# A change to a kernel

A Trainium2 kernel in Tile for eight cores. Each change is traced through the code before it is run; then its result is given, and at the end why.

## The inputs

From the reference program:

~~~python
D_MODEL = 1024
BATCH = 1
SEQ = 512
DEPTH = 2
MEM_LEN = 256
N_EVEN = (DEPTH + 1) // 2
N_ODD = DEPTH // 2
MIX_WIDTH = D_MODEL
EPS = 1e-6
Q_BLOCK = 128
HGRN_DIM = 128
HGRN_WIDTH = MIX_WIDTH // 2
HGRN_HEADS = HGRN_WIDTH // HGRN_DIM
HGRN_CHUNK = 64
DIFF_WIDTH = MIX_WIDTH - HGRN_WIDTH
DIFF_HEADS = 4
DIFF_V_DIM = DIFF_WIDTH // DIFF_HEADS
DIFF_QK_DIM = DIFF_V_DIM // 2
FOX_WIDTH = MIX_WIDTH // 2
FOX_HEADS = 8
FOX_DIM = FOX_WIDTH // FOX_HEADS
CONV_CH = MIX_WIDTH - FOX_WIDTH
CONV_WIDTH = 31
XATTN_HEADS = 4
XATTN_DIM = D_MODEL // XATTN_HEADS
D_FF = 2816
EVEN_IN = 4 * HGRN_WIDTH + 3 * DIFF_WIDTH
EVEN_SPLITS = [HGRN_WIDTH, 2 * HGRN_WIDTH, 3 * HGRN_WIDTH, 4 * HGRN_WIDTH,
               4 * HGRN_WIDTH + DIFF_WIDTH, 4 * HGRN_WIDTH + 2 * DIFF_WIDTH]
ODD_IN = 3 * FOX_WIDTH + FOX_HEADS + 2 * CONV_CH
ODD_SPLITS = [FOX_WIDTH, 2 * FOX_WIDTH, 3 * FOX_WIDTH, 3 * FOX_WIDTH + FOX_HEADS,
              3 * FOX_WIDTH + FOX_HEADS + CONV_CH]
~~~

The reference program's inputs, by name, type and shape, before any split over the cores:

~~~text
x: bfloat16 [1, 512, 1024]
mem: bfloat16 [1, 256, 1024]
ffn_norm_pre: bfloat16 [2, 2, 1024]
ffn_norm_post: bfloat16 [2, 2, 1024]
ffn_w_gate: bfloat16 [2, 2, 1024, 2816]
ffn_w_up: bfloat16 [2, 2, 1024, 2816]
ffn_w_down: bfloat16 [2, 2, 2816, 1024]
mix_norm_pre: bfloat16 [2, 1024]
mix_norm_post: bfloat16 [2, 1024]
even_w_in: bfloat16 [1, 1024, 3584]
even_w_out: bfloat16 [1, 1024, 1024]
hgrn_lb_logits: bfloat16 [1, 512]
hgrn_norm_g: bfloat16 [1, 512]
diff_lambda: bfloat16 [1, 4, 64]
diff_norm_g: bfloat16 [1, 512]
odd_w_in: bfloat16 [1, 1024, 2568]
odd_w_out: bfloat16 [1, 1024, 1024]
fox_f_bias: bfloat16 [1, 8]
conv_w: bfloat16 [1, 31, 512]
conv_b: bfloat16 [1, 512]
conv_ln_g: bfloat16 [1, 512]
conv_ln_b: bfloat16 [1, 512]
xattn_norm_pre: bfloat16 [2, 1024]
xattn_norm_post: bfloat16 [2, 1024]
mem_norm_g: bfloat16 [2, 1024]
xattn_w_q: bfloat16 [2, 1024, 1024]
xattn_w_kv: bfloat16 [2, 1024, 2048]
xattn_w_o: bfloat16 [2, 1024, 1024]
~~~

## The kernel

This version passes the check below. Parts that the changes do not touch are left out, as marked.

~~~python
import math
import numpy as np
import concourse.bass as bass
import concourse.tile as tile
from concourse import mybir
F32 = mybir.dt.float32
BF = mybir.dt.bfloat16
HF = mybir.dt.float16
ACT = mybir.ActivationFunctionType
ALU = mybir.AluOpType
AX = mybir.AxisListType
G8 = [list(range(8))]
# ... lines 13 to 42 left out
def kernel(tc, ins, outs):
    nc = tc.nc
    out = outs[0]
    V, S, P, T, Y = nc.vector, nc.scalar, nc.gpsimd, nc.tensor, nc.sync
    from contextlib import ExitStack
    es = ExitStack()
    with es:
        cst = es.enter_context(tc.tile_pool(name="cst", bufs=1))
# ... lines 51 to 57 left out
        def after(a, b, sync=False):
            cls = mybir.DependencyClass.Sync if sync else mybir.DependencyClass.NoSync
            tc.add_manual_dep(a.ins, b.ins.name, mybir.DependencyInfo(cls, mybir.DependencyReason.DATA), reason="order")
        st = {"act": None, "tab": None, "gate": None, "order": None}
        LE, SI = "natural_log_exp_and_others", "silu_and_others"
        def act_set(name):
            if st["tab"] == name:
                return
            p = S.preload_act_table_set(name)
            if st["act"] is not None:
# ... lines 68 to 70 left out
        def act(name=None, **kw):
# ... lines 72 to 75 left out
            i = S.activation(**kw)
# ... lines 77 to 80 left out
        def hot(t, n, follow):
            for k in range(n):
                i = T.matmul(t, lhsT=ident, rhs=tro[:, 0:256], start=True, stop=True)
                if k == 0:
                    after(i, follow)
        def behind(i):
            if st["order"] is not None:
                after(i, st["order"])
                st["order"] = None
        def pdma(**kw):
            i = P.dma_start(**kw)
            if st["gate"] is not None:
                after(i, st["gate"], True)
            return i
        def ydma(**kw):
            i = Y.dma_start(**kw)
            if st["gate"] is not None:
# ... lines 98 to 105 left out
        S.dma_start(out=cf[:], in_=cdram[:, :])
# ... lines 107 to 194 left out
        def rstd(sq, n, nm, bias=None, keep=None, follow=None, warm=(0, None)):
            ssp = smps(f"ss{nm}")
            hot(ssp[:, 0:256], *warm)
            for c in range(8):
                st["ss"] = T.matmul(ssp[:, 0:32 * n], lhsT=ones[:], rhs=sq[:, :, c, :], start=(c == 0), stop=(c == 7))
                if c == 0 and follow is not None:
                    after(st["ss"], follow)
# ... lines 202 to 205 left out
            kw = {} if bias is None else {"bias": bias[:]}
# ... lines 207 to 216 left out
        def post_norm(y, g, nm, half, h0=0, n=2, out=None, warm=(0, None)):
# ... lines 218 to 224 left out
            V.tensor_tensor(out=hT[:, hs] if out is None else out, in0=hT[:, hs], in1=yg[:, 0:n], op=ALU.add)
        def new_hn(nm):
            return ap.tile([128, 2, 8, 32], HF, name=f"hn{nm}", tag="hn", bufs=2)
        class Raw:
# ... lines 229 to 232 left out
            def prep(self, follow=None):
                self.hg = ap.tile([128, 2, 8, 32], F32, name=f"hgr{self.nm}", tag="ex", bufs=1)
                i = V.tensor_tensor(out=self.hg[:], in0=hT[:], in1=gb(self.g, 2), op=ALU.mult)
                if follow is not None:
                    after(i, follow)
            def start(self, h):
                st["hn"] = V.tensor_tensor(out=self.hn[:, h:h + 1], in0=hT[:, h:h + 1], in1=gb(self.g, 1), op=ALU.mult)
            def exchange(self):
# ... lines 241 to 243 left out
                return tc.collective(replica_groups=G8, shared_outs=[t[:] for t in self.ev] + [self.btc[:]], sems=4)
            def send(self, cc, h):
                self.inc = cc.remote_dma_broadcast_einops(self.ev[h][:], self.hn[:, h], remote_sem=cc.sems[h], repeat="R p c f -> S p R c f")
            def send_b(self, cc, h):
                self.inc = cc.remote_dma_broadcast_einops(self.bt[h], self.b[h], remote_sem=cc.sems[2 + h], repeat="R p f -> S p R f")
            def wait(self, cc, h):
                cc.wait_inc(cc.sems[h], self.inc, acquire=[self.ev[h][:]])
            def wait_b(self, cc, h):
                cc.wait_inc(cc.sems[2 + h], self.inc, acquire=[self.bt[h]])
# ... lines 253 to 279 left out
            def scale(self, h0=0, n=1, bias=None, follow=None):
                hs, nm = slice(h0, h0 + n), f"{self.nm}{h0}"
                sq = self.sqp.pop(h0, None) or self.square(hT[:, hs], f"sqp{nm}", n)
                self.b[h0] = rstd(sq[:, 0:n], n, f"p{nm}", bias=bias, keep=f"b{h0}", follow=follow)
                return self.b[h0]
        class Entry:
            def __init__(self, g, nm):
                self.g, self.nm, self.hn, self.ev = g, nm, new_hn(nm), [None, None]
            def half(self, h):
                pre_norm(self.g, f"{self.nm}{h}", self.hn, h, 1)
                ev = ap.tile([128, 8, 8, 32], HF, name=f"ev{self.nm}{h}", tag=f"ev{h}", bufs=1)
                with tc.collective(replica_groups=G8, shared_outs=[ev[:]], sems=1) as cc:
                    inc = cc.remote_dma_broadcast_einops(ev[:], self.hn[:, h], remote_sem=cc.sems[0], repeat="R p c f -> S p R c f")
                    cc.wait_inc(cc.sems[0], inc, acquire=[ev[:]])
# ... lines 294 to 302 left out
        def columns(ent, follow):
            bp = smps("bcp")
            row = ent.btc[:].rearrange("p r h t -> p (r h t)")
            for b in range(4):
                i = T.matmul(bp[:, b:b + 1], lhsT=row[0:1, b * 128:(b + 1) * 128], rhs=one512[0:1, 0:1], start=True, stop=True)
                if b == 0:
                    after(i, follow)
# ... lines 310 to 320 left out
        def local_mm2(w, rhs, nm, warm=(0, None)):
            st["lm"], res = None, []
            for d in range(2):
                o = mmps(f"lm{nm}{d}")
                if d == 0:
                    hot(o[:, 0:256], *warm)
# ... lines 327 to 334 left out
        def local_mm(w, rhs, nm, n=8, warm=(0, None)):
            st["lm"] = None
            o = mmps(f"lm{nm}")
            hot(o[:, 0:256], *warm)
# ... lines 339 to 345 left out
        def gu(l, j, ev, f, follow=None, warm=0):
# ... lines 347 to 349 left out
            hot(p[:, 0:256], warm, follow)
            for q, w in enumerate((wg, wu)):
                for c in range(8):
                    i = T.matmul(p[0:m, q * 256:(q + 1) * 256], lhsT=w[:, c, f * 128:f * 128 + m], rhs=ev[:, :, c, :],
                                 start=(c == 0), stop=(c == 7))
                    if q == c == 0 and follow is not None:
                        after(i, follow)
# ... lines 357 to 360 left out
        def ffn(l, j, ent, nxt, during=lambda: None, fin=None, then=None, mid=lambda: None, late=lambda: None):
# ... lines 362 to 365 left out
            for h in range(2):
                ev = ent.ev[h]
                for f in range(3):
                    m = 128 if f < 2 else 96
                    if ent.ahead is not None and h == f == 0:
# ... lines 371 to 390 left out
            for h in range(2):
                snd = ap.tile([128, 8, 8, 32], HF, name=f"snd{nm}{h}", tag=f"snd{h}", bufs=1)
                rcv = ap.tile([128, 8, 8, 32], HF, name=f"rcv{nm}{h}", tag=f"rcv{h}", bufs=1)
                for dp in range(4):
# ... lines 395 to 405 left out
                    if dp == 3:
                        ia = S.copy(out=o[:, 0], in_=src[:, 0])
                        iv = V.tensor_copy(out=o[:, 1], in_=pds[1][:].rearrange("p (d r t) -> p d r t", d=2, r=8)[:, 1])
                    elif dp % 2 == 0:
                        ia = S.copy(out=o, in_=src)
                    else:
                        iv = V.tensor_copy(out=o, in_=src)
                    if h == 1 and ia is not None:
# ... lines 414 to 418 left out
                    if h == 0 and ia is not None:
                        after(ia, st["silu"])
                    if h == 0 and iv is not None:
                        after(iv, st["hh"])
                with tc.collective(replica_groups=G8, shared_outs=[rcv[:]], sems=1) as cc:
                    inc = cc.remote_dma_broadcast_einops(rcv[:], snd[:], remote_sem=cc.sems[0], rearrange="R p S c f -> S p R c f")
                    cc.wait_inc(cc.sems[0], inc, acquire=[rcv[:]])
                rcvs.append(rcv)
            def total(h, n=0):
                yps = mmps(f"ys{nm}")
                hot(yps[:, 0:256], n, st["ss"] if h else st["dd"])
# ... lines 430 to 433 left out
            if isinstance(nxt, Raw):
                nxt.prep(st["hh"] if l == j == 0 else st["mark", 0])
                with nxt.exchange() as cc:
# ... lines 437 to 443 left out
                    nxt.scale(0, follow=st["ss"])
# ... lines 445 to 449 left out
                    if callable(then):
# ... lines 451 to 453 left out
                        nxt.scale(1, follow=nxt.ahead[2])
                    else:
                        p = gu(*then, nxt.ev[0], 0, st["ss"], 6)
                        nxt.ahead = (p, st["mk"])
                        nxt.scale(1, follow=st["gul"])
# ... lines 459 to 466 left out
            with tc.collective(replica_groups=G8, shared_outs=[o[:] for o in oas], sems=2) as cc:
# ... lines 468 to 471 left out
                for h in range(2):
                    cc.wait_inc(cc.sems[h], incs[h], acquire=[oas[h][:]])
            for k, o in enumerate(oas):
                for q in range(4):
                    w = (Y, S)[q % 2].dma_start(out=out[0].rearrange("(r h t) (q f) -> h q t r f", r=8, h=2, q=4)[k, q], in_=o[32 * q:32 * q + 32])
# ... lines 477 to 499 left out
            ln = ap.tile([128, 1], F32, name=f"lno{h}", tag="nma", bufs=4)
            act(out=ln[:], in_=co[:], func=ACT.Ln, scale=1.0 / 1024, bias=epsb[:])
            rs = ap.tile([128, 1], F32, name=f"rso{h}", tag="nma", bufs=4)
            act(out=rs[:], in_=ln[:], func=ACT.Exp, scale=-0.5, bias=lnh[:])
            return pt, rs
        def residual_tp():
            pt = mmps("ptr")
            for h in range(2):
                for c in range(8):
                    q, o = c // 2, 256 * h + (c % 2) * 128
                    i = T.matmul(pt[32 * q:32 * q + 32, o:o + 128], lhsT=st["hTh"][:, h, c, :], rhs=identh, start=True, stop=True, tile_position=(0, 32 * q))
                    if h == c == 0:
                        after(i, st["sum"])
            xT = ap.tile([128, 512], F32, name="xT", tag="rse", bufs=1)
            S.copy(out=xT[:], in_=pt[:])
            st["xT"] = xT
        def load_big(dram, nm, tag="wl", bufs=2):
            w = wp.tile([128, 8, 1024], BF, name=f"w{nm}", tag=tag, bufs=bufs)
            for h in range(4):
                ydma(out=w[:, 2 * h:2 * h + 2, :], in_=dram[256 * h:256 * h + 256].rearrange("(c p) f -> p c f", p=128))
            return w
        kvs = {}
        mem = {}
        gM = cst.tile([128, 16], BF, name="gM")
        def mem_prep():
            mt = ap.tile([128, 2, 1024], BF, name="mt", tag="arg", bufs=1)
            ydma(out=mt[:], in_=ins["mem"][0].rearrange("(b p) d -> p b d", p=128))
            VM = cst.tile([16, 128], BF, name="VM")
            ydma(out=VM[:], in_=ins["mem_norm_g"][:, :].rearrange("l (c p) -> (l c) p", p=128))
            mem["mt"], mem["VM"] = mt, VM
        def mem_norm():
            mt = mem["mt"]
            tpg = smps("tpg", (128, 16), BF)
            after(T.transpose(tpg[:], mem["VM"][:], ident[0:16, 0:16]), st["gu", 0])
            V.tensor_copy(out=gM[:], in_=tpg[:])
            ssm = cst.tile([128, 2], F32, name="ssm")
            jnk = ap.tile([128, 1024], BF, name="jnk", tag="hg", bufs=2)
            for b in range(2):
                act(out=jnk[:], in_=mt[:, b, :], func=ACT.Square, accum_out=ssm[:, b:b + 1])
            P.tensor_scalar(out=ssm[:], in0=ssm[:], scalar1=1.0 / 1024, scalar2=EPS, op0=ALU.mult, op1=ALU.add)
            P.tensor_tensor(out=ssm[:], in0=ssm[:], in1=mhalf[:], op=ALU.pow)
            mh = ap.tile([128, 2, 1024], HF, name="mh", tag="ST", bufs=1)
            for b in range(2):
                V.tensor_scalar(out=mh[:, b, :], in0=mt[:, b, :], scalar1=ssm[:, b:b + 1], scalar2=None, op0=ALU.mult)
            mem["h"] = mh
        def mem_tp():
            mem["tp"] = []
            for b in range(2):
                tp = ps.tile([128, 8, 128], HF, name="tpm", tag="mm", bufs=6)
                for c in range(8):
                    i = T.transpose(tp[:, c, :], mem["h"][:, b, c * 128:(c + 1) * 128], identh)
                    if b == c == 0:
                        after(i, st["ss"])
                mem["tp"].append(tp)
        def mem_out():
            mnT = ap.tile([128, 8, 256], HF, name="mnT", tag="mn1", bufs=1)
            for b in range(2):
                i = S.copy(out=mnT[:, :, b * 128:(b + 1) * 128], in_=mem["tp"][b][:])
                for q in st["act"]:
                    after(i, q)
            mem["n"], mem["g"] = mnT, gM
        def load_kv(l):
            w = wp.tile([128, 8, 256], BF, name=f"wkv{l}", tag="wkv", bufs=1)
            ydma(out=w[:, :, 0:128], in_=ins["xattn_w_kv"][l, :, bass.ds(pid * 128, 128)].rearrange("(c p) f -> p c f", p=128))
            ydma(out=w[:, :, 128:256], in_=ins["xattn_w_kv"][l, :, bass.ds(pid * 128 + 1024, 128)].rearrange("(c p) f -> p c f", p=128))
            return w
        def fold(l, w, follow=None):
            wf = ap.tile([128, 8, 256], HF, name=f"wkf{l}", tag=("ST", "snd0")[l], bufs=1)
            i = P.tensor_tensor(out=wf[:], in0=w[:], in1=bc(gM[:, l * 8:l * 8 + 8], 256), op=ALU.mult)
# ... lines 569 to 581 stand in the diff
            kv = ap.tile([128, 512], HF, name=f"kvo{l}", tag=("xq", "kvo1")[l], bufs=1)
            S.copy(out=kv[:], in_=pk[:])
            kvs["own", l] = kv
        def mem_exchange(l):
            kv = kvs["own", l]
            kva = cst.tile([128, 8, 512], HF, name=f"kva{l}")
            with tc.collective(replica_groups=G8, shared_outs=[kva[:]], sems=1) as cc:
                inc = cc.remote_dma_broadcast_einops(kva[:], kv[:], remote_sem=cc.sems[0], repeat="R p f -> S p R f")
                cc.wait_inc(cc.sems[0], inc, acquire=[kva[:]])
            kvs[l] = kva
        def xattn(l, ymix, wq, wo, ent):
            nm = f"x{l}"
            kva = kvs[l]
            q = Raw(gain("xpre", l), ggain("mx", l), nm)
            q.prep(st["pt"])
            q.join(ymix, gain("mpost", l), False, 0, 2, (3, st["le"]))
            hn = q.hn
            fol = st["ss"]
            bq = q.scale(0, 2, lns)
            ent.prep()
            qp = local_mm(wq, lambda k: hn[:, :, k, :], f"q{nm}", warm=(14, fol))
            qT = ap.tile([128, 8, 64], HF, name=f"qT{nm}", tag="xq", bufs=1)
            for c in range(0, 8, 4):
                V.tensor_tensor(out=qT[:, c:c + 4].rearrange("p c (h t) -> p h c t", h=2), in0=qp[:, :, c:c + 4],
                                in1=bq.rearrange("p (h t) -> p h t", h=2).unsqueeze(2).to_broadcast([128, 2, 4, 32]), op=ALU.mult)
            sp = mmps(f"sx{nm}")
            hot(sp[:, 0:256], 6, st["le"])
            for hd in range(4):
                hp, h2 = hd // 2, hd % 2
                for i in range(2):
                    sx = T.matmul(sp[hp * 64:hp * 64 + 64, h2 * 256:(h2 + 1) * 256], lhsT=qT[:, 2 * hd + i, :], rhs=kva[:, 2 * hd + i, 0:256],
                             start=(i == 0), stop=(i == 1))
            nmx = ap.tile([128, 2], F32, name=f"nmx{nm}", tag="nmx", bufs=1)
            for h2 in range(2):
                V.tensor_reduce(out=nmx[:, h2:h2 + 1], in_=sp[:, h2 * 256:(h2 + 1) * 256], axis=AX.X, op=ALU.max, negate=True)
            pe = ap.tile([128, 2, 256], HF, name=f"pe{nm}", tag="xpe", bufs=1)
            rsum = ap.tile([128, 2], F32, name=f"rsum{nm}", tag="xrs", bufs=1)
            for h2 in range(2):
                act(out=pe[:, h2, :], in_=sp[:, h2 * 256:(h2 + 1) * 256], func=ACT.Exp, bias=nmx[:, h2:h2 + 1], accum_out=rsum[:, h2:h2 + 1])
            for h2 in range(2):
# ... lines 622 to 628 stand in the diff
            pT = ap.tile([128, 4, 128], HF, name=f"pT{nm}", tag="xpT", bufs=1)
            V.tensor_copy(out=pT[:], in_=tp[:])
            for hd in range(4):
                hp, h2 = hd // 2, hd % 2
                for i in range(2):
                    c = 2 * hd + i
                    for sc in range(2):
                        ox = T.matmul(op[:, c * 64:(c + 1) * 64], lhsT=kva[:, c, 256 + sc * 128:256 + sc * 128 + 128],
                                 rhs=pT[:, h2 * 2 + sc, hp * 64:hp * 64 + 64], start=(sc == 0), stop=(sc == 1))
            oT = ap.tile([128, 8, 64], HF, name=f"oT{nm}", tag="xo", bufs=1)
            V.tensor_copy(out=oT[:, 0:4], in_=op[:, 0:256].rearrange("p (c t) -> p c t", c=4))
            S.copy(out=oT[:, 4:8], in_=op[:, 256:512].rearrange("p (c t) -> p c t", c=4))
            yp = local_mm(wo, lambda k: oT[:, k, :], f"o{nm}", warm=(5, ox))
            with ent.exchange() as cc:
                for h in range(2):
                    ent.join(yp[:, h:h + 1], gain("xpost", l), False, h, 1, (3, st["ss"] if h else st["le"]))
                    ent.send(cc, h)
                ent.wait(cc, 0)
                fol = st["ss"]
                ent.scale(0)
                ent.send_b(cc, 0)
                p = gu(l, 1, ent.ev[0], 0, fol, 14)
                ent.ahead = (p, st["mk"])
                ent.scale(1, follow=st["gul"])
                ent.wait(cc, 1)
                ent.wait_b(cc, 0)
                ent.send_b(cc, 1)
                ent.wait_b(cc, 1)
        def scores(qTt, kTt, nm, rows, follow=None, blocks=(3, 2, 1, 0)):
            sps = {}
            for b in blocks:
                n = (b + 1) * 128
                sps[b] = mmps(f"sa{nm}")
                i = T.matmul(sps[b][:, 0:n], lhsT=qTt[0:rows, b * 128:(b + 1) * 128], rhs=kTt[0:rows, 0:n], start=True, stop=False)
                if follow is not None:
                    after(i, follow)
                st["sc"] = T.matmul(sps[b][:, n - 128:n], lhsT=ident, rhs=negm, start=False, stop=True)
            return sps
        def attention(qTt, kTt, nm, o, vt, rows=67, bias=None, fill=lambda b: None, sps=None):
            PT = ap.tile([128, 4, 512], HF, name=f"PT{nm}", tag="PT", bufs=1)
            order = (3, 2, 1, 0)
            nms = {}
            sps = sps or scores(qTt, kTt, nm, rows)
            for b in order:
                n = (b + 1) * 128
                sp = sps[b]
                nmx = ap.tile([128, 1], F32, name=f"nma{nm}", tag="nma", bufs=4)
                if bias is None:
                    after(V.tensor_reduce(out=nmx[:], in_=sp[:, 0:n], axis=AX.X, op=ALU.max, negate=True), st["la"])
                else:
                    V.tensor_tensor_reduce(out=sp[:, 0:n], in0=sp[:, 0:n], in1=bias[:, 0:n], scale=1.0, scalar=-3.0e38,
                                           op0=ALU.add, op1=ALU.max, accum_out=nmx[:])
                    V.tensor_scalar(out=nmx[:], in0=nmx[:], scalar1=-1.0, scalar2=None, op0=ALU.mult)
                nms[b] = nmx
            fill(4)
            for b in order:
                n = (b + 1) * 128
                pe = ap.tile([128, 512], HF, name=f"pea{nm}", tag="pea", bufs=2)
                rsum = ap.tile([128, 1], F32, name=f"rsa{nm}", tag="rsa", bufs=2)
                act(out=pe[:, 0:n], in_=sps[b][:, 0:n], func=ACT.Exp, bias=nms[b][:], accum_out=rsum[:])
                V.reciprocal(out=rsum[:], in_=rsum[:])
                V.tensor_scalar(out=pe[:, 0:n], in0=pe[:, 0:n], scalar1=rsum[:], scalar2=None, op0=ALU.mult)
                fill(b)
                tp = smps(f"tpa{nm}", (128, 4, 128), HF)
# ... lines 693 to 696 left out
                for j in range(b + 1):
                    st["od"] = T.matmul(o[:, ob], lhsT=vt(j), rhs=PT[:, j, ob], start=(j == 0), stop=(j == b))
# ... lines 699 to 701 left out
        def load_even():
# ... lines 703 to 712 left out
            L["kv"] = load_kv(0)
# ... lines 714 to 726 left out
        def even_first(ent):
            pqf, pqk = mmps("pqf"), mmps("pqk")
            return ((pqf, pqk),) + even_proj(ent, 0, pqf, pqk, L["ev"])
        def even_mixer(ent, w, wo):
# ... lines 731 to 744 left out
            L["kv1"] = load_kv(1)
# ... lines 746 to 759 left out
            after(V.tensor_tensor(out=o3, in0=o3, in1=ent.bt[1], op=ALU.mult), i)
            sd = ap.tile([128, 256], F32, name="sd", tag="sd", bufs=1)
            act(out=sd[:], in_=zz[:], func=ACT.Ln, bias=1.0)
            fg = ap.tile([128, 256], F32, name="fg", tag="fg", bufs=1)
            fgi = act(out=fg[:], in_=sd[:], func=ACT.Exp, scale=-1.0)
            kh = ap.tile([128, 256], HF, name="kh", tag="hh01", bufs=1)
            khi = V.tensor_tensor(out=kh[:], in0=zz[:], in1=fg[:], op=ALU.mult)
            after(bfill(), khi)
            cs = ap.tile([128, 256], F32, name="cs", tag="yp", bufs=1)
            V.tensor_tensor_scan(out=cs[:], data0=one256[:], data1=sd[:], initial=0.0, op0=ALU.mult, op1=ALU.add)
            qd = ap.tile([128, 512], HF, name="qd", tag="qatt", bufs=1)
            tk = lambda t: t.rearrange("p (r h t) -> p r h t", r=8, h=2)
            hm = lambda t: t.rearrange("p (h r t) -> p r h t", h=2, r=8)
            after(act(out=tk(qd[0:64, :]), in_=hm(pqk[0:64, :]), func=ACT.Copy, scale=0.125), fgi)
            S.copy(out=tk(kd[0:64, :]), in_=hm(pqk[64:128, :]))
            P.memset(qd[64:67, :], 1.0)
            lv = [128, 64, 32, 16]
            arg = ap.tile([128, 4, 256], F32, name="arg", tag="arg", bufs=1)
            for li, h in enumerate(lv):
                nb = 256 // (2 * h)
                c4 = cs[:].rearrange("p (b x) -> p b x", x=2 * h)
                a4 = arg[:, li, :].rearrange("p (b x) -> p b x", x=2 * h)
                bd = c4[:, :, h - 1:h].to_broadcast([128, nb, h])
                E = V if li < 2 else P
                E.tensor_tensor(out=a4[:, :, 0:h], in0=c4[:, :, 0:h], in1=bd, op=ALU.subtract)
                E.tensor_tensor(out=a4[:, :, h:2 * h], in0=bd, in1=c4[:, :, h:2 * h], op=ALU.subtract)
            la = ap.tile([128, 256], F32, name="la", tag="fg", bufs=1)
            c16 = cs[:].rearrange("p (b x) -> p b x", x=16)
            st["la"] = V.tensor_tensor(out=la[:].rearrange("p (b x) -> p b x", x=16), in0=c16, in1=c16[:, :, 7:8].to_broadcast([128, 16, 16]), op=ALU.subtract)
            lk = ap.tile([128, 256], BF, name="lk", tag="hh10", bufs=1)
            lq = ap.tile([128, 256], BF, name="lq", tag="hh11", bufs=1)
            act(out=lk[:], in_=la[:], func=ACT.Exp)
            act(out=lq[:], in_=la[:], func=ACT.Exp, scale=-1.0)
            V.tensor_tensor(out=lk[:], in0=lk[:], in1=kh[:], op=ALU.mult)
            V.tensor_tensor(out=lq[:], in0=lq[:], in1=qh[:], op=ALU.mult)
            nce = ap.tile([128, 1], F32, name="nce")
            V.tensor_scalar(out=nce[0:64, :], in0=cs[0:64, 255:256], scalar1=-1.0, scalar2=None, op0=ALU.mult)
            kx = ap.tile([128, 256], HF, name="kx", tag="hh02", bufs=1)
            qx = ap.tile([128, 256], HF, name="qx", tag="hh12", bufs=1)
            act(out=kx[0:64, :], in_=cs[0:64, :], func=ACT.Exp, bias=nce[0:64, :])
            act(out=qx[0:64, :], in_=cs[64:128, :], func=ACT.Exp, scale=-1.0)
            st["kx"] = V.tensor_tensor(out=kx[0:64, :], in0=kx[0:64, :], in1=kh[0:64, :], op=ALU.mult)
            V.tensor_tensor(out=tok4(qx[0:64, :]), in0=tok4(qx[0:64, :]), in1=tok(pqf[0:64, :], 1), op=ALU.mult)
            vt = ap.tile([128, 4, 256], HF, name="vt", tag="vt", bufs=1)
            ST = ap.tile([128, 4, 512], HF, name="ST", tag="ST", bufs=1)
            snd = ap.tile([128, 8, 2, 64], HF, name="sndm", tag="sndm", bufs=1)
            A, B = [None, None], [None, None]
            def values(b0):
                pv = mmps("pvt")
                for b in (b0, b0 + 1):
                    for c in range(8):
                        st["od"] = T.matmul(pv[:, (b - b0) * 256:(b - b0 + 1) * 256], lhsT=evc[:, c, b * 128:(b + 1) * 128], rhs=w[:, c, 256:512],
                                            start=(c == 0), stop=(c == 7))
                        if b == b0 and c == 0:
                            after(st["od"], mk)
                pv2 = pv[:].rearrange("p (b v) -> p b v", b=2)
                for q in range(2):
                    st["vt"] = act(out=vt[:, b0 + q, :], in_=pv2[:, q], func=ACT.Copy, scale=bcol[:, b0 + q:b0 + q + 1])
            def values2():
                values(2)
                gp = smps("gp")
                for c in range(4):
                    for k in range(8):
                        i = T.matmul(gp[:, c * 64:(c + 1) * 64], lhsT=wgt[:, k, c * 128:(c + 1) * 128], rhs=hn[:, :, k, :], start=(k == 0), stop=(k == 7))
# ... lines 824 to 830 stand in the diff
                    pr = slice(64 * a, 64 * a + 64)
                    for i in range(2):
                        u = i * 128
                        T.matmul(A[a][:, u:u + 128], lhsT=lk[pr, u:u + 128], rhs=lq[pr, u:u + 128], start=True, stop=True)
                    T.matmul(A[a][:, 256:384], lhsT=kl[pr, 0, 0:128], rhs=ql[pr, 0, 128:256], start=True, stop=True)
                for j in range(2):
                    T.matmul(X[:, j * 256:(j + 1) * 256], lhsT=kx[0:64, j * 128:(j + 1) * 128], rhs=qx[0:64, :], start=True, stop=True)
                for a in range(2):
                    S.copy(out=ST[:, 2 * a, a * 256 + 128:a * 256 + 256], in_=A[a][:, 256:384])
                    S.copy(out=ST[:, a, 256:512], in_=X[:, a * 256:(a + 1) * 256])
            def levels():
                B[0], B[1] = mmps("hB0"), mmps("hB1")
                for a in range(2):
                    pr = slice(64 * a, 64 * a + 64)
                    for i in range(2):
                        u = i * 128
                        T.matmul(B[a][:, u:u + 128], lhsT=kl[pr, 1, u:u + 128], rhs=ql[pr, 1, u:u + 128], start=True, stop=False, skip_group_check=True)
                for a in range(2):
                    pr = slice(64 * a, 64 * a + 64)
                    for i in range(4):
                        u, q = 64 * i, i % 2
                        T.matmul(B[a][64 * q:64 * q + 64, u:u + 64], lhsT=kl[pr, 2, u:u + 64], rhs=ql[pr, 2, u:u + 64],
                                 start=False, stop=False, skip_group_check=True)
                for a in range(2):
                    pr = slice(64 * a, 64 * a + 64)
                    for i in range(8):
                        u, q = 32 * i, i % 4
                        T.matmul(B[a][32 * q:32 * q + 32, u:u + 32], lhsT=kl[pr, 3, u:u + 32], rhs=ql[pr, 3, u:u + 32],
                                 start=False, stop=(i == 7), skip_group_check=True, tile_position=(64 * a, 32 * q))
                for j in range(4):
                    a, u = j // 2, (j % 2) * 128
                    V.tensor_copy(out=ST[:, j, j * 128:(j + 1) * 128], in_=B[a][:, u:u + 128])
                    V.copy_predicated(out=ST[:, j, j * 128:(j + 1) * 128], mask=leafm[:], data=A[a][:, u:u + 128])
            values(0)
            ex = ap.tile([128, 4, 256], HF, name="ex", tag="ex", bufs=1)
            for d in range(2):
                j = act(out=ex[:, 2 * d:2 * d + 2], in_=arg[:, 2 * d:2 * d + 2], func=ACT.Exp)
                after(j, st["vt"])
            for li, h in enumerate(lv):
                def hv(t, s, h=h):
                    return t.rearrange("p (b x) -> p b x", x=2 * h)[:, :, s * h:(s + 1) * h]
                E = V if li < 2 else P
                E.tensor_tensor(out=hv(kl[:, li, :], 0), in0=hv(kh[:], 0), in1=hv(ex[:, li, :], 0), op=ALU.mult)
                i = E.tensor_tensor(out=hv(ql[:, li, :], 1), in0=hv(qh[:], 1), in1=hv(ex[:, li, :], 1), op=ALU.mult)
            L["kv1"] = fold(1, L["kv1"], i)
            work = {4: values2, 3: lambda: None, 2: leaves, 1: levels, 0: lambda: None}
            od = mmps("od")
            attention(qd, kd, nm, od, lambda j: vt[:, j, 128:256], fill=lambda b: work[b]())
            for h in range(2):
                g4 = GG[:, 0:4, 32 * h:32 * h + 32]
                after(V.tensor_tensor(out=g4, in0=g4, in1=ent.b[h].unsqueeze(1).to_broadcast([128, 4, 32]), op=ALU.mult), st["pt"])
            silu_ps(GG[:, 0:4, :], GG[:, 0:4, :], "gg", [128, 4, 64], 0, st["pt"])
            V.tensor_tensor(out=GG[:, 0:4, :], in0=GG[:, 0:4, :], in1=bc(gB[:, 16:20], 64), op=ALU.mult)
            S.copy(out=snd[:, :, 1, :], in_=od[:].rearrange("p (r t) -> p r t", r=8))
            oh = mmps("oh")
            apply_v(oh, lambda j: vt[:, j, 0:128], ST)
# ... lines 887 to 899 stand in the diff
            sq = ap.tile([128, 8, 64], BF, name="sqe", tag="sq", bufs=2)
            rse = ap.tile([128, 512], F32, name="rse", tag="rse", bufs=1)
            V.tensor_tensor(out=yy[:, 0:4, :], in0=r5[:, :, 0, 0, :], in1=r5[:, :, 1, 0, :], op=ALU.add)
            V.scalar_tensor_tensor(out=yy[:, 4:8, :], in0=r5[:, :, 1, 1, :], scalar=nlam[:], in1=r5[:, :, 0, 1, :], op0=ALU.mult, op1=ALU.add)
            for q in range(2):
                cq, fq = slice(4 * q, 4 * q + 4), slice(256 * q, 256 * q + 256)
                act(out=sq[:, cq], in_=yy[:, cq], func=ACT.Square)
                V.tensor_tensor(out=yy[:, cq], in0=yy[:, cq], in1=GG[:, cq], op=ALU.mult)
                sse = smps("sse")
                if q == 0:
                    hot(sse[:, 0:256], 12, st["kv"])
                st["sse"] = T.matmul(sse[:, 0:256], lhsT=ones[:], rhs=sq[:, cq], start=True, stop=True)
                act(out=rse[:, fq], in_=sse[:, 0:256], func=ACT.Ln, scale=1.0 / 128, bias=epsb[:])
                act(out=rse[:, fq], in_=rse[:, fq], func=ACT.Exp, scale=-0.5)
                V.tensor_tensor(out=yb[:, cq], in0=yy[:, cq], in1=rse[:, fq].rearrange("p (c t) -> p c t", c=4), op=ALU.mult)
            yp = local_mm2(wo, lambda k: yb[:, k, :], "woe", warm=(10, st["sse"]))
            return mk, yp
        def silu_ps(o, x, nm, shape, p0, follow):
            e = ap.tile([128] + shape[1:], F32, name=f"se{nm}", tag="se", bufs=1)
            sl = e[p0:p0 + shape[0]]
            after(V.tensor_scalar(out=sl, in0=x, scalar1=-40.0, scalar2=None, op0=ALU.max), follow)
            act(out=sl, in_=sl, func=ACT.Exp, scale=-1.0)
            act(out=sl, in_=sl, func=ACT.Ln, bias=1.0)
            act(out=sl, in_=sl, func=ACT.Exp, scale=-1.0)
            V.tensor_tensor(out=o, in0=x, in1=sl, op=ALU.mult)
        def load_odd():
            w = wp.tile([128, 8, 321], BF, name="wod", tag="wmix", bufs=1)
            src = ins["odd_w_in"][0]
            def ld(o, n, off):
                ydma(out=w[:, :, o:o + n], in_=src[:, bass.ds(off, n)].rearrange("(c p) f -> p c f", p=128))
            ld(0, 64, pid * 64)
            ld(64, 64, pid * 64 + 512)
            ld(128, 64, pid * 64 + 1544)
            ld(192, 64, pid * 64 + 2056)
            ld(256, 64, pid * 64 + 1024)
            with nc.allow_non_contiguous_dma("one column"):
                ld(320, 1, pid + 1536)
            return w
        def odd_proj(ent, h, o, lo, w):
            a = None
            for c in range(8):
                b = T.matmul(o, lhsT=w[:, c, lo:lo + 128], rhs=ent.ev[h][:, :, c, :], start=(c == 0), stop=(c == 7))
                a = a or b
            return a, b
        def odd_first(ent):
            pag, pqk = smps("pag0"), mmps("pqk1")
            a, _ = odd_proj(ent, 0, pag[:, 0:256], 128, L["od"][0])
            _, b = odd_proj(ent, 0, pqk[:, 0:256], 0, L["od"][0])
            return (pag, pqk), a, b
        def odd_mixer(ent, w, wo):
            nm = "od"
            ev = ent.ev
            evc = tok_contig(ev)
            (pag0, pqk), _, _ = ent.ahead
            pv = mmps("pvt1")
            pag = [pag0, smps("pag1")]
            qo = ap.tile([128, 512], BF, name="qo", tag="qatt", bufs=1)
            ko = ap.tile([128, 512], BF, name="ko", tag="sd", bufs=1)
            se = ap.tile([128, 2, 256], F32, name="seo", tag="ST", bufs=1)
            def halves(t, h):
                return t.rearrange("p (r h t) -> p h r t", r=8, h=2)[:, h]
            def qk(h):
                o3 = pqk[:, h * 256:(h + 1) * 256].rearrange("p (r t) -> p r t", r=8)
                V.scalar_tensor_tensor(out=halves(qo[0:64, :], h), in0=o3[0:64], scalar=0.125, in1=ent.bt[h][0:64], op0=ALU.mult, op1=ALU.mult)
# ... lines 964 to 969 left out
            def gated(h, lead, tail):
# ... lines 971 to 978 left out
                if tail is not None:
# ... lines 980 to 997 left out
            L["wq1"] = load_big(ins["xattn_w_q"][1], "wq1")
# ... lines 999 to 1019 left out
            hot(pFs[0][:, 0:256], 6, st["sc"])
# ... lines 1021 to 1027 left out
            for d in range(2):
                S.copy(out=Fr[:, 256 * d:256 * d + 256], in_=pFs[d][:, 0:256])
# ... lines 1030 to 1047 left out
            st["sent"] = S.copy(out=snd[0:64, :, :], in_=oo[0:64, :].rearrange("p (r t) -> p r t", r=8))
            rcv = ap.tile([128, 8, 64], HF, name="rcvo", tag="rcvm", bufs=1)
            with tc.collective(replica_groups=G8, shared_outs=[rcv[:]], sems=1) as cc:
                inc = cc.remote_dma_broadcast_einops(rcv[:], snd[:], remote_sem=cc.sems[0], rearrange="R p S f -> S p R f")
                cc.wait_inc(cc.sems[0], inc, acquire=[rcv[:]])
# ... lines 1053 to 1056 left out
            hot(mup[:, 0:256], 9, st["od"])
# ... lines 1058 to 1077 left out
                V.tensor_tensor(out=xc[C, cs_], in0=xc[C, cs_], in1=bc(gB[C, 32 + 4 * q:36 + 4 * q], 64), op=ALU.add)
                act(out=rcv[C, cs_], in_=xc[C, cs_], func=ACT.Silu)
            act_set(LE)
            yp = local_mm2(wo, lambda k: rcv[:, k, :], "woo", warm=(18, st["sse"]))
            return mk, yp
        def output(cc, h, ys, oas, incs):
            pt, rs = ys
            ot = ap.tile([128, 256], BF, name="ot", tag="pea", bufs=2)
            i = V.scalar_tensor_tensor(out=ot[:], in0=pt[:, 0:256], scalar=rs[:, 0:1], in1=st["xT"][:, 256 * h:256 * h + 256], op0=ALU.mult, op1=ALU.add)
            st["ot"] = i
            incs.append(cc.remote_dma_broadcast_einops(oas[h][:], ot[:], remote_sem=cc.sems[h], repeat="R p f -> S p R f"))
        one512 = cst.tile([128, 512], F32, name="one512")
        P.memset(one512[:], 1.0)
        one256 = one512[:, 0:256]
        kl = cst.tile([128, 4, 256], HF, name="kl")
        ql = cst.tile([128, 4, 256], HF, name="ql")
        P.memset(kl[:], 0.0)
        P.memset(ql[:], 0.0)
        U = cst.tile([128, 544], HF, name="U")
        P.memset(U[:], 0.0)
        e00 = Raw(gain("fpre", 0, 0), None, "f00")
        with e00.exchange() as cc:
            for h in range(2):
                e00.start(h)
                e00.send(cc, h)
            for h in range(2):
                e00.scale(h)
                e00.send_b(cc, h)
                e00.wait(cc, h)
            for h in range(2):
                e00.wait_b(cc, h)
        eev = Raw(gain("mpre", 0), ggain("fm", 0), "ev")
        L = {}
        GG = cst.tile([128, 8, 64], F32, name="GG")
        lpb = cst.tile([128, 4, 64], BF, name="lpb")
        fbb = cst.tile([128, 1], BF, name="fbb")
        alf = ap.tile([128, 512], F32, name="alf", tag="se", bufs=1)
        gB = cst.tile([128, 128], F32, name="gB")
        kd = cst.tile([128, 512], HF, name="kd")
        fb = cst.tile([128, 1], F32, name="fb")
        lpr = cst.tile([128, 2, 64], F32, name="lpr")
        lps = cst.tile([128, 2], F32, name="lps")
        nlam = cst.tile([128, 1], F32, name="nlam")
        dg = cst.tile([128, 16, 64], BF, name="dg")
        def mid00():
            st["gate"] = st["mark", 0]
            mem_prep()
            st["gate"] = None
            mem_norm()
        def during00():
            st["gate"] = st["mark", 0]
            load_gains()
            pdma(out=VB[16:20, :], in_=ins["hgrn_norm_g"][0].rearrange("(c p) -> c p", p=128))
            pdma(out=VB[20:24, :], in_=ins["diff_norm_g"][0].rearrange("(c p) -> c p", p=128))
            pdma(out=VB[24:32, 64:128], in_=ins["conv_ln_g"][0].rearrange("(c p) -> c p", p=64))
            pdma(out=VB[32:40, 64:128], in_=ins["conv_ln_b"][0].rearrange("(c p) -> c p", p=64))
            for hh in range(2):
                pdma(out=VB[40:41, 64 * hh:64 * hh + 64], in_=ins["conv_b"][:, bass.ds(ppid * 64, 64)])
            for hh in range(2):
                pdma(out=VB[41:72, 64 * hh:64 * hh + 64], in_=ins["conv_w"][0, :, bass.ds(ppid * 64, 64)])
            pdma(out=lpb[:], in_=ins["diff_lambda"][0].partition_broadcast(128))
            pdma(out=fbb[:], in_=ins["fox_f_bias"][:, bass.ds(ppid, 1)].to_broadcast([128, 1]))
            pdma(out=alf[64:67, :], in_=adram[bass.ds(ppid, 1)].rearrange("a r s -> (a r) s"))
            load_down(0, 0, ffw[0, 0][2])
            L["ev"] = load_even()
            st["gate"] = None
            gains()
            L["kv"] = fold(0, L["kv"])
        ffn(0, 0, e00, eev, during00, mid=mid00, late=mem_tp, then=even_first)
        mem_out()
        tpb = smps("tpb", (128, 128), BF)
        after(T.transpose(tpb[:], VB[:], ident), st["dd"])
        after(V.tensor_copy(out=gB[:], in_=tpb[:]), st["hT"])
        V.tensor_scalar(out=GG[:, 4:8, :], in0=bc(gB[:, 20:24], 64), scalar1=0.8, scalar2=None, op0=ALU.mult)
        after(V.tensor_copy(out=kd[64:67, :], in_=alf[64:67, :]), st["dd"])
        after(V.tensor_copy(out=fb[:], in_=fbb[:]), st["dd"])
        i = V.tensor_tensor(out=lpr[:], in0=lpb[:, 0::2, :], in1=lpb[:, 1::2, :], op=ALU.mult)
        after(i, st["dd"])
        V.tensor_reduce(out=lps[:], in_=lpr[:], axis=AX.X, op=ALU.add)
        wev = L["ev"]
        act(out=lps[:], in_=lps[:], func=ACT.Exp)
        V.tensor_tensor(out=nlam[:], in0=lps[:, 1:2], in1=lps[:, 0:1], op=ALU.subtract)
        lam_init = 0.8 - 0.6 * math.exp(0.0)
        V.tensor_scalar(out=nlam[:], in0=nlam[:], scalar1=-lam_init, scalar2=None, op0=ALU.add)
        mk, yp = even_mixer(eev, wev, lambda: load_big(ins["even_w_out"][0], "woe"))
        st["gate"] = st["sent"]
        wq0 = load_big(ins["xattn_w_q"][0], "wq0")
        wo0 = load_big(ins["xattn_w_o"][0], "wo0")
        st["gate"] = st["le"]
        ffw[0, 1] = load_ffn(0, 1)
        st["gate"] = None
        e01 = Raw(gain("fpre", 0, 1), ggain("xf", 0), "f01")
        xattn(0, yp, wq0, wo0, e01)
        e10 = Raw(gain("fpre", 1, 0), ggain("ff"), "f10")
        def during01():
            mem_exchange(1)
            st["gate"] = st["mark", 0]
            ffw[1, 0] = load_ffn(1, 0)
            st["gate"] = None
            for hh in range(2):
                pr = slice(64 * hh, 64 * hh + 64)
                wv = gB[pr, 41 + hh:41 + hh + 32].rearrange("p (k two) -> p k two", two=2)[:, :, 0:1]
                i = P.tensor_tensor(out=dg[pr], in0=wv.to_broadcast([64, 16, 64]), in1=i2[pr, :].unsqueeze(1).to_broadcast([64, 16, 64]), op=ALU.mult)
                after(i, st["mark", 1], True)
        ffn(0, 1, e01, e10, during01, then=(1, 0))
        eod = Raw(gain("mpre", 1), ggain("fm", 1), "od")
        def during10():
            st["gate"] = st["mark", 0]
            L["od"] = load_odd(), load_woo()
            st["gate"] = None
        def load_woo():
            woo = wp.tile([128, 8, 1024], BF, name="woo", tag="wl", bufs=2)
            for hh in range(2):
                for q in range(2):
                    ydma(out=woo[64 * hh:64 * hh + 64, 4 * q:4 * q + 4, :],
                         in_=ins["odd_w_out"][0, 512 * hh + 256 * q:512 * hh + 256 * q + 256].rearrange("(c p) f -> p c f", p=64))
            return woo
        ffn(1, 0, e10, eod, during10, then=odd_first)
        wod, woo = L["od"]
        mk, yp = odd_mixer(eod, wod, woo)
        st["gate"] = st["sent"]
        ffw[1, 1] = load_ffn(1, 1)
        wo1 = load_big(ins["xattn_w_o"][1], "wo1")
        st["gate"] = None
        e11 = Raw(gain("fpre", 1, 1), ggain("xf", 1), "f11")
        xattn(1, yp, L["wq1"], wo1, e11)
        hTh = ap.tile([128, 2, 8, 32], HF, name="hTh", tag="ex", bufs=1)
        P.tensor_copy(out=hTh[:], in_=hT[:])
        st["hTh"] = hTh
        own32 = ap.tile([128, 32], F32, name="own32", tag="xpT", bufs=1)
        P.tensor_tensor(out=own32[:], in0=ident[:, 0:32], in1=ident[:, 32:64], op=ALU.add)
        for q in (2, 3):
            P.tensor_tensor(out=own32[:], in0=own32[:], in1=ident[:, 32 * q:32 * q + 32], op=ALU.add)
        ffn(1, 1, e11, output)
~~~

## The check

Each version is built for the chip and then run in the instruction-level simulator with its race detector on. The run must end, and the outputs must be finite and agree with the reference within bounds. A version can fail by a data race, a semaphore race, a deadlock, NaN or inf, wrong values, a read of memory that it has not written, or a refusal by the build. The simulator fills memory that was never written with NaN and refuses most reads of bytes that still belong to an earlier tile. Tile gives a tile its slot at its first write; tiles of one tag take their slots in the order in which the code first writes them, while other ready work may be reordered; a deadlock over slots is found when the kernel is built. The race detector takes semaphore waits and drains, with what follows from them, as order. Queue order serves between TensorE's matmuls and transposes, except in the row-tile case below; on another engine it does not order a compute instruction's write after an earlier compute instruction's read, whatever the distance. It also counts as data races, when nothing orders them, two engines on one PSUM bank and 32-partition quadrant, reads included; two matmuls from different row tiles of one tiling mode into one bank and quadrant; and two Pool instructions in which different Q7 cores both read or both write the same 16 partitions, the cores being counted from each operand's start partition. A wait on an engine's compute instruction covers its earlier compute instructions. Most reads of SBUF or PSUM bytes last written under another tensor's name are refused, padding included.

## Change 1, to the kernel above

~~~diff
--- before.py
+++ after.py
@@ -569,13 +569,13 @@
             if follow is not None:
                 after(i, follow)
             return wf
-        def mem_kv(l, w):
+        def mem_kv(l, w, follow=None):
             mnT = mem["n"]
             pk = mmps("pk")
             for c in range(8):
                 i = T.matmul(pk[:, 0:256], lhsT=w[:, c, 0:128], rhs=mnT[:, c, :], start=(c == 0), stop=(c == 7))
                 if c == 0:
-                    after(i, st["od"])
+                    after(i, st["od"] if follow is None else follow)
             for b in range(2):
                 for c in range(8):
                     st["kv"] = T.matmul(pk[:, 256 + b * 128:384 + b * 128], lhsT=mnT[:, c, b * 128:(b + 1) * 128], rhs=w[:, c, 128:256], start=(c == 0), stop=(c == 7))
@@ -622,7 +622,10 @@
                 V.reciprocal(out=rsum[:, h2:h2 + 1], in_=rsum[:, h2:h2 + 1])
                 V.tensor_scalar(out=pe[:, h2, :], in0=pe[:, h2, :], scalar1=rsum[:, h2:h2 + 1], scalar2=None, op0=ALU.mult)
             op = mmps(f"ox{nm}")
-            hot(op[:, 0:256], 14, sx)
+            if l == 0:
+                mem_kv(1, L["kv1"], sx)
+            else:
+                hot(op[:, 0:256], 14, sx)
             tp = smps(f"tpx{nm}", (128, 4, 128), HF)
             for q in range(4):
                 T.transpose(tp[:, q, :], pe[:, q // 2, (q % 2) * 128:(q % 2) * 128 + 128], identh)
@@ -824,7 +827,6 @@
                         if c == k == 0:
                             after(i, st["od"])
                 S.copy(out=GG[:, 0:4, :], in_=gp[:, 0:256].rearrange("p (c t) -> p c t", c=4))
-                mem_kv(0, L["kv"])
             def leaves():
                 A[0], A[1], X = mmps("hA0"), mmps("hA1"), mmps("hX")
                 for a in range(2):
@@ -887,13 +889,13 @@
             st["sent"] = V.tensor_copy(out=snd[:, :, 0, :], in_=oh[:].rearrange("p (r t) -> p r t", r=8))
             rcv = ap.tile([128, 8, 2, 64], HF, name="rcvm", tag="rcvm", bufs=1)
             kva = cst.tile([128, 8, 512], HF, name="kva0")
+            mem_kv(0, L["kv"])
             with tc.collective(replica_groups=G8, shared_outs=[rcv[:], kva[:]], sems=2) as cc:
-                ik = cc.remote_dma_broadcast_einops(kva[:], kvs["own", 0][:], remote_sem=cc.sems[1], repeat="R p f -> S p R f")
                 inc = cc.remote_dma_broadcast_einops(rcv[:], snd[:], remote_sem=cc.sems[0], rearrange="R p S c f -> S p R c f")
                 cc.wait_inc(cc.sems[0], inc, acquire=[rcv[:]])
+                ik = cc.remote_dma_broadcast_einops(kva[:], kvs["own", 0][:], remote_sem=cc.sems[1], repeat="R p f -> S p R f")
                 cc.wait_inc(cc.sems[1], ik, acquire=[kva[:]])
             kvs[0] = kva
-            mem_kv(1, L["kv1"])
             r5 = rcv[:].rearrange("p (h m) c t -> p h m c t", m=2)
             yy = ap.tile([128, 8, 64], F32, name="yy", tag="yy", bufs=1)
             yb = ap.tile([128, 8, 64], HF, name="yb", tag="yb", bufs=1)
~~~

### Trace

1. The diff, hunk by hunk.
 - `mem_kv` gains `follow`, which replaces `st["od"]` as the order edge on its first matmul.
 - In `xattn`, for `l == 0`, the 14 `hot` matmuls into `op` give way to `mem_kv(1, L["kv1"], sx)`. It touches `pk` (PSUM), `mnT`, `wkf1` (tag `snd0`) and `kvo1`.
 - `mem_kv(0, L["kv"])` leaves `values2`.
 - It comes back after `st["sent"]` and the `kva` tile() call. The kva send moves behind the rcv wait, and `mem_kv(1, ...)` goes from there.

2. Names and operands. `mem_kv(0)` still runs before `kvs["own", 0]` is read by the broadcast. `mem_kv(1)` runs in `xattn(0)`, before `mem_exchange(1)` in `during01` reads `kvs["own", 1]`. `sx` is assigned by the score loop just above its use. `st["kv"]`, used by `hot(sse..., 12, st["kv"])`, is now set by `mem_kv(0)`, printed earlier than that use. The matmul operands are the same SBUF tiles and PSUM output. These close.

3. Does `op` lose its first writer? Its later matmuls `op[:, c * 64:(c + 1) * 64]` run with `start=(sc == 0)` for c = 0, 4 and 7 alike. All 512 columns are written before `oT` reads them. Closed.

4. Does `wkf1` survive until `xattn(0)`? Its tag is `("ST", "snd0")[1]`, that is `snd0`. The next printed `snd0` tile is `snd{nm}0` in `ffn(0, 1)`, after `xattn(0)`. For `mnT`, tag `mn1`, no other user is printed; the left-out lines could hold one. `kvo0` has tag `xq`. `qT` takes `xq` in `xattn(0)`, after the send that reads `kvo0`, so that order runs forward.

5. Does `wkf0` survive its move? `fold(0, ...)` creates `wf` with `tag=("ST", "snd0")[l], bufs=1`, so l = 0 gives tag `ST`, one slot. It is 8 × 256 × 2 = 4096 bytes per partition. `L["kv"] = fold(0, L["kv"])` makes this the tile that `mem_kv(0)` reads as `w`. In `even_mixer`, `ST = ap.tile([128, 4, 512], HF, name="ST", tag="ST", bufs=1)` wants the same single slot.

6. Order before the change. `work[4]` is `values2`, run by `fill(4)`, and it ended in `mem_kv(0)`. `leaves` comes at b = 2 and makes the first printed ST write, `S.copy(out=ST[:, 2 * a, a * 256 + 128:...])`. The last reader of `wkf0` thus stood ahead of that write and needed nothing from ST.

7. Order after the change. At fill 4 there are no kv matmuls. At b = 2, `leaves` wants the slot while `wkf0` still has 8 + 16 = 24 matmuls to be read by. The release of a tile depends on all its accessors, so the copy into ST waits for the last of those 24. At b = 1, `levels` copies into ST too and waits alike. Could the kv matmuls simply be scheduled ahead of those copies?

8. Their output is `pk = mmps("pk")`. Printed just before is `oh = mmps("oh")` with `apply_v(oh, lambda j: vt[:, j, 0:128], ST)`, whose first write to `oh` needs ST as operand. Tiles of one tag are first written in code order, so `pk` gets its slot only after `oh` is written. The chain is: ST write → release of `wkf0` → matmuls into `pk` → first write of `oh` → ST write. It closes on itself.

9. Does this depend on how `mmps` or `apply_v` are written? Both bodies are left out. `tpm` shows the PSUM tag `mm` with `bufs=6`. If `mmps` uses that tag, a second count agrees. `hA0`, `hA1` and `hX` are held until their copies into ST, `hB0` and `hB1` until theirs, and `od` until the copy into `snd`. The scores of b = 1 and 0 were written earlier and can drain. That makes six slots, five of them stuck behind ST. `od` could free one, but `oh` precedes `pk` in that tag and cannot be written. The `st["od"]` edge on the first kv matmul need not be counted; the cycle stands without it.

10. The remaining place is the kva send after the rcv wait. Its semaphore is `cc.sems[1]`, apart from `sems[0]`, and its wait comes after it. Each core sends before waiting on that semaphore, so no cycle among cores arises. The 14 or so warm matmuls lost affect only time.

11. Weighing: the slot cycle between `wkf0`, ST, `oh` and `pk` holds on every schedule and is met while the build assigns slots, before any simulated value exists. The possible unseen `mn1` user ranks below it. The forecast is a deadlock over slots found at build.

Verdict before the run: it deadlocks (chance of passing: 4 in 100).

### Result

The version deadlocked.

~~~text
concourse.bass_interp.DeadlockException: Deadlock detected!
Tile ST_777 (needed by I-917, InstTensorCopy from kernel.py::841) is waiting for a slot of tag 'ST' (without tag= or offset=, a tile's tag is its name) of pool 'ap' (bufs=1); all of that tag's slots are held by wkf0_436.
If the tiles on a line above must be live at the same time, raise bufs= for their tag or give some of them another tag.
Core 0, ins I-920, InstTensorCopy from kernel.py::842 deadlocked waiting for instruction I-918, InstTensorCopy from kernel.py::842 to start in instruction I-920
Core 0, ins I-965, InstCopyPredicated from kernel.py::865 deadlocked waiting for instruction I-964, InstTensorCopy from kernel.py::864 to complete in instruction I-965
Core 0, ins I-965, InstCopyPredicated from kernel.py::865 deadlocked waiting for instruction I-917, InstTensorCopy from kernel.py::841 to complete in instruction I-965
Core 0, ins I-966, InstTensorCopy from kernel.py::864 deadlocked waiting for instruction I-964, InstTensorCopy from kernel.py::864 to start in instruction I-966
Core 0, ins I-967, InstCopyPredicated from kernel.py::865 deadlocked waiting for instruction I-917, InstTensorCopy from kernel.py::841 to complete in instruction I-967
Core 0, ins I-967, InstCopyPredicated from kernel.py::865 deadlocked waiting for instruction I-966, InstTensorCopy from kernel.py::864 to complete in instruction I-967
Core 0, ins I-967, InstCopyPredicated from kernel.py::865 deadlocked waiting for instruction I-965, InstCopyPredicated from kernel.py::865 to start in instruction I-967
Core 0, ins I-970, InstTensorCopy from kernel.py::8
~~~

## Trying a fix

Steps 5 to 8 found this fault: ST_777's slot is held by wkf0_436, and I-917 and I-920 are copies into ST. The repair gives ST the slot of `arg`, also 4096 bytes, whose last printed readers are the two `ex` exponentials ahead of `attention`.

~~~diff
--- before.py
+++ after.py
@@ -805,5 +805,5 @@
             V.tensor_tensor(out=tok4(qx[0:64, :]), in0=tok4(qx[0:64, :]), in1=tok(pqf[0:64, :], 1), op=ALU.mult)
             vt = ap.tile([128, 4, 256], HF, name="vt", tag="vt", bufs=1)
-            ST = ap.tile([128, 4, 512], HF, name="ST", tag="ST", bufs=1)
+            ST = ap.tile([128, 4, 512], HF, name="ST", tag="arg", bufs=1)
             snd = ap.tile([128, 8, 2, 64], HF, name="sndm", tag="sndm", bufs=1)
             A, B = [None, None], [None, None]
~~~

The first copy into `ST` now waits only for the exponentials that read `arg`, and these need nothing from `ST`. `wkf0` keeps its own slot until `mem_kv(0)` ends, and no byte is added. A left-out user of `arg`, or of `mn1` or `snd0`, whose tiles now live into `xattn(0)`, could still close a second cycle. That is the main remaining risk. Chance of passing: 78 in 100.

The patched version passed the check.

The run confirms that `ST` fits in the `arg` slot and that `mem_kv(0)` can stay late; nothing ran on a chip. The forecast's "waits only for the exponentials" holds for the slot alone: that copy also reads `A[a]`, so it waits for matmuls too. The patch cures the fault for the check and gives up no part of the change. A tag of its own for `wkf0` would also break the cycle, for 4096 bytes more per partition, untested.

## Why change 1 failed

The stated Tile rules decide the case: a tile gets its slot at its first write, after the release of the tile that holds it, and tiles of one tag are first written in code order. Before the change, `mem_kv(0, L["kv"])` stood in `values2`, run by `fill(4)`, so every reader of `wkf0` came ahead of the first write of `ST` and needed nothing made from it. After the change the first write of `ST` waits for those readers, while their output `pk` waits, by the order of its tag, for the first write of `oh`, which reads `ST`.

On a chip. The build stops while the instructions are being ordered, so no program exists and nothing reaches a chip.

The trace in hindsight. Steps 5 to 8 decided it. The message confirms the holder and the waiting tile; it does not print the link from `oh` to `pk`. That link in step 8, and the six-slot count in step 9, rest on the left-out body of `mmps`, and on `apply_v` for the reads of `ST`. The count recomputes: `hA0`, `hA1`, `hX`, `hB0`, `hB1` and `od` are six, five of them behind `ST`. The doubts of steps 4 and 10, over `mn1` and the later kva send, are settled for the check by the patched version, which keeps both the late `mem_kv(1, L["kv1"], sx)` and the send order.

To carry over. When a reader of a tile is moved later in the code, look up that tile's tag and `bufs`, and check that no reader needs, through its data, an order edge or the slot order of another tag, the first write of the tile that is to take its slot. A reader that stands behind that write in the code is not by itself a fault, since ready work may be moved ahead of it.
